# A change to a kernel

A Trainium2 kernel in Tile. Each change is traced through the code before it is run; then its result is given, and at the end why.

## The inputs

From the reference program:

~~~python
D_MODEL = 2048
BATCH = 1
SEQ = 256
DEPTH = 2
SSM_EXPAND = 2
D_INNER = SSM_EXPAND * D_MODEL
SSM_HEAD_DIM = 64
SSM_HEADS = D_INNER // SSM_HEAD_DIM
SSM_GROUPS = 8
SSM_STATE = 128
CONV_WIDTH = 4
CHUNK = 256
GN = SSM_GROUPS * SSM_STATE
CONV_DIM = D_INNER + 2 * GN
IN_PROJ_DIM = D_INNER + CONV_DIM + SSM_HEADS
N_Q_HEADS = 32
N_KV_HEADS = 4
HEAD_DIM = 64
WINDOW = 128
BLOCK = 128
KV_DIM = N_KV_HEADS * HEAD_DIM
D_FF = -(-8 * D_MODEL // (3 * 256)) * 256
N_A_LAYERS = DEPTH // 2
N_B_LAYERS = DEPTH - N_A_LAYERS
EPS = 1e-6
kernel_name = "yoco_ssd_swa_sink_alibi_sandwich"
_drawn_inputs = setup_inputs
def setup_inputs(seed: int = 0) -> dict:
    key = jax.random.key(seed)
    ks = jax.random.split(key, 20)
    f32 = jnp.float32
    nA, nB = N_A_LAYERS, N_B_LAYERS
    def normal(k, shape, scale):
        return jax.random.normal(k, shape, f32) * scale
    x = jax.random.normal(ks[0], (BATCH, SEQ, D_MODEL), f32)
    norm_w = 1.0 + normal(ks[1], (DEPTH, 4, D_MODEL), 0.02)
    ssm_w_in = normal(ks[2], (nA, D_MODEL, IN_PROJ_DIM), D_MODEL ** -0.5)
    ssm_conv_w = normal(ks[3], (nA, CONV_WIDTH, CONV_DIM), CONV_WIDTH ** -0.5)
    ssm_conv_b = normal(ks[4], (nA, CONV_DIM), 0.01)
    dt0 = jnp.exp(jax.random.uniform(ks[5], (nA, SSM_HEADS), f32, np.log(1e-3), np.log(1e-1)))
    ssm_dt_bias = dt0 + jnp.log(-jnp.expm1(-dt0))
    ssm_A_log = jnp.log(jax.random.uniform(ks[6], (nA, SSM_HEADS), f32, 1.0, 16.0))
    ssm_D = 1.0 + normal(ks[7], (nA, SSM_HEADS), 0.02)
    ssm_norm_w = 1.0 + normal(ks[8], (nA, D_INNER), 0.02)
    ssm_w_out = normal(ks[9], (nA, D_INNER, D_MODEL), D_INNER ** -0.5)
    kv_norm_w = 1.0 + normal(ks[10], (D_MODEL,), 0.02)
    w_kv = normal(ks[11], (D_MODEL, 2 * KV_DIM), D_MODEL ** -0.5)
    attn_w_q = normal(ks[12], (nB, D_MODEL, N_Q_HEADS * HEAD_DIM), D_MODEL ** -0.5)
    attn_sinks = normal(ks[13], (nB, N_Q_HEADS), 0.5)
    attn_w_o = normal(ks[14], (nB, N_Q_HEADS * HEAD_DIM, D_MODEL), (N_Q_HEADS * HEAD_DIM) ** -0.5)
    ffn_w_gate = normal(ks[15], (DEPTH, D_MODEL, D_FF), D_MODEL ** -0.5)
    ffn_w_up = normal(ks[16], (DEPTH, D_MODEL, D_FF), D_MODEL ** -0.5)
    ffn_w_down = normal(ks[17], (DEPTH, D_FF, D_MODEL), D_FF ** -0.5)
    return {"x": x, "norm_w": norm_w,
            "ssm_w_in": ssm_w_in, "ssm_conv_w": ssm_conv_w, "ssm_conv_b": ssm_conv_b,
            "ssm_dt_bias": ssm_dt_bias, "ssm_A_log": ssm_A_log, "ssm_D": ssm_D,
            "ssm_norm_w": ssm_norm_w, "ssm_w_out": ssm_w_out,
            "kv_norm_w": kv_norm_w, "w_kv": w_kv,
            "attn_w_q": attn_w_q, "attn_sinks": attn_sinks, "attn_w_o": attn_w_o,
            "ffn_w_gate": ffn_w_gate, "ffn_w_up": ffn_w_up, "ffn_w_down": ffn_w_down}
def setup_inputs(seed=0):
    import zlib
    import numpy as np
    out = dict(_drawn_inputs(seed))
    spreads = {}
    factors = {'ssm_conv_b': 3.985,
     'ssm_D': 4.529,
     'ssm_norm_w': 2.796,
     'kv_norm_w': 4.181,
     'attn_sinks': 6.683}
    for name, (base, spread) in spreads.items():
        noise = np.random.default_rng([zlib.crc32(name.encode()), seed]).standard_normal(out[name].shape)
        drawn = base * np.exp(spread * noise) if base else spread * noise
        out[name] = __import__('jax').numpy.asarray(drawn.astype(out[name].dtype))
    for name, factor in factors.items():
        out[name] = (out[name] * factor).astype(out[name].dtype)
    return out
~~~

## The kernel

This version passes the check below. Parts that the changes do not touch are left out, as marked.

~~~python
from contextlib import ExitStack
import concourse.bass as bass
import concourse.tile as tile
from concourse import mybir
from concourse.masks import make_identity
from concourse._compat import with_exitstack
F32 = mybir.dt.float32
F32R = mybir.dt.float32r
AF = mybir.ActivationFunctionType
ALU = mybir.AluOpType
AX = mybir.AxisListType
P = 128
T = 256
NT = 2
D = 2048
KD = D // P
DI = 4096
NG = 8
FF = 5632
KF = FF // P
EPS = 1e-6
NH = 64
CW = 512
HW = CW // 2
SUB = 2
RAWB = 5
CVB = 4
SPAIRS = 3
def both(*pairs):
    return [(c, i) for i in pairs for c in "AB"]
def pair_order(kts, npairs, lead, each, last_a):
    rest = range(npairs, kts // SUB)
    a_ = [("A", i) for i in rest]
    b_ = [("B", i) for i in rest]
    n = lead + each * npairs
    na = len(a_) - last_a
    subs = a_[:na] + b_[: n - na]
    seq = subs[:lead]
    for i in range(npairs):
        seq += [("M", i)] + subs[lead + each * i : lead + each * (i + 1)]
    return seq + [("E", 0)] + a_[na:] + b_[n - na :]
UNIT = both(3) + [("M", 0)] + both(4) + [("M", 1)] + both(5) + [("M", 2), ("E", 0)] + both(6, 7)
DOWN = [pair_order(KF, 6, 8, 3, 4), pair_order(KF, 8, 2, 2, 4)]
WOUT = [pair_order(DI // P, 3, 13, 3, 2), pair_order(DI // P, 6, 2, 2, 3)]
class Weights:
    def __init__(self, nc, pool, specs, scaled, raw_ahead=RAWB - 1, cv_ahead=CVB - 1):
        self.nc, self.pool, self.specs, self.scaled = nc, pool, specs, scaled
        self.raw_ahead, self.cv_ahead = raw_ahead, cv_ahead
        self.subs, self.first = [], {}
        for i, (key, ap) in enumerate(specs):
            if isinstance(ap, tuple):
                if ap[0] == "b":
                    for part in ("a", "g", "13", "24"):
                        self.subs.append((i, part, SUB, CW, key + part))
                continue
            a = ap.shape[1]
            n = ap.shape[2]
            per = (SUB * CW) // n
            for s in range(0, a, per):
                self.first.setdefault(key, len(self.subs))
                self.subs.append((i, s, per, n, key))
        self.raw = []
        self.cv = []
        self.pin = lambda ins: ins
        self.pos = 0
    def _load(self, upto):
        while len(self.raw) < min(upto, len(self.specs)):
            key, ap = self.specs[len(self.raw)]
            if isinstance(ap, tuple):
                t = self.pool.tile([P, 2, CW], F32, tag="raw", name="raw", bufs=RAWB)
                for k in range(2):
                    self.nc.sync.dma_start(t[:, k : k + 1, :], ap[1 + k])
            else:
                _, a, n = ap.shape
                t = self.pool.tile([P, a, n], F32, tag="raw", name="raw", bufs=RAWB)
                self.nc.sync.dma_start(t[:], ap)
            self.raw.append(t)
    def _mixed(self, i, part):
        ta, tb = self.raw[i - 1], self.raw[i]
        return {"a": lambda: ta[:], "g": lambda: tb[:, 0:1, :], "13": lambda: self.t13[:],
                "24": lambda: self.t24[:]}[part]()
    def _sums(self, i):
        ta, tb = self.raw[i - 1], self.raw[i]
        t13, t24 = [self.spool.tile([P, 2, CW], F32, tag="t%d" % n, name="t%d" % n) for n in (13, 24)]
        self.t13, self.t24 = t13, t24
        for o, p, q in ((t13[:], ta[:], tb[:, 1:2, :].broadcast_to([P, 2, CW])),
                        (t24[:, 0, :], t13[:, 0, :], ta[:, 1, :]),
                        (t24[:, 1, :], t24[:, 0, :], tb[:, 0, :])):
            self.keep(self.nc.vector.tensor_tensor(o, p, q, ALU.add))
    def _convert(self, upto):
        nc = self.nc
        while len(self.cv) < min(upto, len(self.subs)):
            i, s, per, n, key = self.subs[len(self.cv)]
            self._load(i + 1)
            if isinstance(s, str):
                src = self._mixed(i, s)
                per = src.shape[1]
            else:
                src = self.raw[i][:, s : s + per, :]
            hi = self.pool.tile([P, per, n], F32R, tag="whi", name="whi", bufs=CVB)
            lo = self.pool.tile([P, per, n], F32R, tag="wlo", name="wlo", bufs=CVB)
            if key in self.scaled:
                k0 = per * (len(self.cv) - self.first[key])
                for k in range(per):
                    f = self.scaled[key][:, k0 + k : k0 + k + 1]
                    nc.scalar.activation(hi[:, k, :], src[:, k, :], AF.Copy, scale=f)
                    nc.vector.scalar_tensor_tensor(lo[:, k, :], src[:, k, :], f, hi[:, k, :].bitcast(F32),
                                                   ALU.mult, ALU.subtract)
            else:
                self.pin(nc.scalar.copy(hi[:], src))
                self.pin(nc.vector.tensor_tensor(lo[:], src, hi[:].bitcast(F32), ALU.subtract))
            if s == "g":
                self._sums(i)
            self.cv.append((hi, lo))
    def start(self):
        self._load(1 + self.raw_ahead)
    def next(self, key):
        i, s, per, n, k = self.subs[self.pos]
        assert k == key, (k, key)
        self._load(i + 1)
        self._convert(self.pos + 1)
        self._load(i + 1 + self.raw_ahead)
        self._convert(self.pos + 1 + self.cv_ahead)
        r = self.cv[self.pos]
        self.cv[self.pos] = None
        self.pos += 1
        return r[0], r[1], s, per
@with_exitstack
def tile_yoco(ctx: ExitStack, tc: tile.TileContext, a: dict):
# ... lines 130 to 134 left out
    def wap(w, k0, nk, n0, nn):
        return w.rearrange("(kt p) n -> p kt n", p=P)[:, k0 : k0 + nk, n0 : n0 + nn]
    specs = []
    scaled = {}
    def add(key, w, kts, n0, nn=CW):
        nk = SUB * CW // nn
        for k in range(0, kts, nk):
            specs.append((key, wap(w, k, nk, n0, nn)))
    def add2(key, w, kts, n0):
        for i in range(2):
            add("%s_%d" % (key, i), w, kts, n0 + HW * i, HW)
    for half in range(2):
        if half == 0:
            for k in range(0, KD, 4):
                for i in range(2):
                    specs.append(("B0", wap(w_in, k, 4, 8192 + HW * i, HW)))
            specs.append(("dt", wap(w_in, 0, KD, 10240, 64)))
        else:
            add2("B1", w_in, KD, 8192 + CW)
        add2("C%d" % half, w_in, KD, 9216 + CW * half)
# ... lines 155 to 157 left out
    def add_pairs(key, order, *blocks):
        (wa, ca), (wb, cb) = blocks
        for kind, i in order:
            e, o = SUB * i, SUB * i + 1
            if kind == "M":
                specs.append((key + "M", ("a", wap(wa, e, 1, ca, CW), wap(wb, o, 1, cb, CW))))
                specs.append((key + "M", ("b", wap(wa, o, 1, ca, CW), wap(wb, e, 1, cb, CW))))
            elif kind != "E":
                w, c = blocks["AB".index(kind)]
                specs.append((key + kind, wap(w, e, SUB, c, CW)))
    for p in range(2):
        wo = a["ssm_w_out"][0]
        add_pairs("wout_%d" % p, WOUT[p], (wo, 2 * CW * p), (wo, 2 * CW * p + CW))
    def add_ffn(l):
        wg, wu = a["ffn_w_gate"][l], a["ffn_w_up"][l]
        for u in range(FF // CW):
            if u == 0:
                add("gate%d_%d" % (l, u), wg, KD, CW * u)
                add("up%d_%d" % (l, u), wu, KD, CW * u)
                continue
            add_pairs("unit%d_%d" % (l, u), UNIT, (wg, CW * u), (wu, CW * u))
        wd = a["ffn_w_down"][l]
        for p in range(2):
            add_pairs("down%d_%d" % (l, p), DOWN[p], (wd, 2 * CW * p), (wd, 2 * CW * p + CW))
    add_ffn(0)
    add("kv", a["w_kv"], KD, 0)
# ... lines 184 to 188 left out
    cpool = ctx.enter_context(tc.tile_pool(name="cpool", bufs=1))
    wpool = ctx.enter_context(tc.tile_pool(name="wpool", bufs=1))
    xtpool = ctx.enter_context(tc.tile_pool(name="xtpool", bufs=1))
    psum = ctx.enter_context(tc.tile_pool(name="psum", bufs=8, space=bass.MemoryType.PSUM))
    dram = ctx.enter_context(tc.tile_pool(name="dram", bufs=1, space=bass.MemoryType.DRAM))
    W = Weights(nc, wpool, specs, scaled)
    W.keep = tc.keep_in_program_order
    def bank():
        return psum.tile([P, CW], F32, tag="bank", name="bank")
    ident = cpool.tile([P, P], F32, tag="ident", name="ident")
    make_identity(nc, ident[:])
    neghalf = cpool.tile([P, 1], F32, tag="neghalf", name="neghalf")
    nc.gpsimd.memset(neghalf[:], -0.5)
    def rstd_of(pool, parts, n):
        ms = pool.tile([P, 1], F32, tag="ms", name="ms", bufs=4)
        if parts.shape[1] > 1:
            nc.vector.tensor_reduce(ms[:], parts, AX.X, ALU.add)
            nc.vector.tensor_scalar(ms[:], ms[:], 1.0 / n, EPS, ALU.mult, ALU.add)
        else:
            nc.vector.tensor_scalar(ms[:], parts, 1.0 / n, EPS, ALU.mult, ALU.add)
        rs = pool.tile([P, 1], F32, tag="rs", name="rs", bufs=4)
        nc.gpsimd.tensor_tensor(rs[:], ms[:], neghalf[:], ALU.pow)
        return rs
    def new_xt(pool=xtpool):
        xx = pool.tile([P, KD, 2, T], F32R, tag="xx", name="xx")
        return xx[:, :, 0, :], xx[:, :, 1, :], xx
    def split_bank(dh, dl, src):
        nc.scalar.copy(dh, src)
        nc.vector.tensor_tensor(dl, src, dh.bitcast(F32), ALU.subtract)
    def rstd_last(pool, pre, ss):
        ms = pool.tile([P, 1], F32, tag="ms", name="ms", bufs=4)
        nc.vector.tensor_scalar(ms[:], ss, 1.0 / D, pre, ALU.mult, ALU.add)
        rs = pool.tile([P, 1], F32, tag="rs", name="rs", bufs=4)
        nc.gpsimd.tensor_tensor(rs[:], ms[:], neghalf[:], ALU.pow)
        return rs
    def norm_stats(pool, h, t):
        ss = pool.tile([P, 4], F32, tag="ss", name="ss", bufs=4)
        for c in range(4):
            hs = h[:, t, CW * c : CW * (c + 1)]
            junk = pool.tile([P, CW], mybir.dt.bfloat16, tag="junk", name="junk", bufs=1)
            nc.scalar.activation(junk[:], hs, AF.Square, accum_out=ss[:, c : c + 1])
        return rstd_of(pool, ss[:], D)
    def to_xt(src, t, c, g, xt):
        xh, xl, _ = xt
# ... lines 233 to 246 left out
    def load_g(pool, vec, tag):
        g = pool.tile([P, D], F32, tag=tag, name=tag)
        nc.sync.dma_start(g[:], vec.rearrange("(o n) -> o n", o=1).broadcast_to([P, D]))
        return g
    gt = cpool.tile([P, 2, 4, KD], F32, tag="gt", name="gt")
    gkv = cpool.tile([P, KD], F32, tag="gkv", name="gkv")
# ... lines 253 to 255 left out
    ones_pp = cpool.tile([P, P], F32, tag="ones_pp", name="ones_pp")
    nc.gpsimd.memset(ones_pp[:], 1.0)
    def bb_mm(o, wh, wl, xx, kt, kts):
        def both():
            nc.tensor.matmul(o, wh, xx[:, kt, :, :].rearrange("p a t -> p (a t)"), start=(kt == 0),
                             stop=(kt == kts - 1))
        if kt == 0:
            both()
        nc.tensor.matmul(o[:, :T], wl, xx[:, kt, 0, :], start=False, stop=False)
        if kt:
            both()
    def b_form(key, xt, kts, hook=None, pre=None):
        xx = xt[2]
# ... lines 269 to 272 left out
        while k0 < kts:
            if pre is not None and k0:
                pre(k0)
            hi, lo, _, per = W.next(key)
# ... lines 277 to 285 left out
    def fold(o, bk):
        for ct in range(2):
            nc.scalar.copy(o[:, ct, :], bk[ct][:, T:])
            nc.vector.tensor_tensor(o[:, ct, :], bk[ct][:, :T], o[:, ct, :], ALU.add)
    def a_form(key, xt, kts, n0=0, nn=CW, hook=None):
        xh, xl = xt[:2]
        bk = [bank() for _ in range(NT)]
        k0 = 0
        while k0 < kts:
            hi, lo, _, per = W.next(key)
            for kk in range(per):
                a_mm(bk, xh, xl, hi, lo, kk, k0 + kk, kts, n0, nn)
            k0 += per
            if hook is not None:
                hook()
        return bk
    def a_mm(bk, xh, xl, hi, lo, kk, kt, kts, n0, nn, ts=range(NT)):
        for t in ts:
            o = bk[t][:, :nn]
            sh = xh[:, kt, P * t : P * (t + 1)]
            sl = xl[:, kt, P * t : P * (t + 1)]
            wh = hi[:, kk, n0 : n0 + nn]
            wl = lo[:, kk, n0 : n0 + nn]
            nc.tensor.matmul(o, sh, wh, start=(kt == 0), stop=False)
            nc.tensor.matmul(o, sh, wl, start=False, stop=False)
            nc.tensor.matmul(o, sl, wh, start=False, stop=(kt == kts - 1))
    def mixed_x(x, i, o, tmp):
        y = tmp[:, 0, :].rearrange("p (k t) -> p k t", k=2)
        f = tmp[:, 1, :].rearrange("p (n t) -> p n t", n=4)
        ks = slice(SUB * i, SUB * i + 2)
        nc.vector.tensor_tensor(y, x[0][:, ks, :].bitcast(F32), x[1][:, ks, :].bitcast(F32), ALU.add)
        e0, e1, o0, o1 = y[:, 0, :P], y[:, 0, P:], y[:, 1, :P], y[:, 1, P:]
        for n, p, q in ((1, e1, o1), (3, e0, e1), (2, e0, f[:, 1, :]), (0, o0, f[:, 2, :])):
            nc.vector.tensor_tensor(f[:, n, :], p, q, ALU.subtract)
        split_bank(o[:, :, 0, :], o[:, :, 1, :], f)
    class Pairs:
        OUT = ("p2", "p4", "p3", "u1")
        def __init__(self, key, order, x, forms):
            self.key, self.x, self.forms = key, x, forms
            self.bk, self.count = {}, {}
            n = {k: sum(kind == k for kind, _ in order) for k in "ABM"}
            self.total = {"p%d" % i: n["M"] for i in range(1, 8)}
            self.total["u1"] = 0
            for k, names in (("A", ("p2", "p4")), ("B", ("p3", "u1"))):
                for name in names:
                    self.total[name] += SUB * n[k]
        def mm(self, name, s, wh, wl):
            if name not in self.bk:
                self.bk[name] = bank()
            n = self.count[name] = self.count.get(name, 0) + 1
            o = self.bk[name][:]
            nc.tensor.matmul(o, s[0], wh, start=(n == 1), stop=False)
            nc.tensor.matmul(o, s[0], wl, start=False, stop=False)
            nc.tensor.matmul(o, s[1], wh, start=False, stop=(n == self.total[name]))
        def raw(self, kt, t):
            ts = slice(P * t, P * (t + 1))
            return self.x[0][:, kt, ts], self.x[1][:, kt, ts]
        def rest(self, kind, i, hi, lo, ts=range(NT)):
            names = ("p2", "p4") if kind == "A" else ("p3", "u1")
            for n in range(SUB):
                for t in ts:
                    self.mm(names[t], self.raw(SUB * i + n, t), hi[:, n, :], lo[:, n, :])
        def item(self, item, terms):
            kind, i = item
            bk, key = self.bk, self.key
            if kind == "M":
                e, o = SUB * i, SUB * i + 1
                fm = [(f[:, 0, :], f[:, 1, :]) for f in (self.forms(i)[:, n] for n in range(4))]
                for part, prods in (("a", (("p1", self.raw(e, 0)), ("p3", fm[0]))),
                                    ("g", (("p2", self.raw(o, 0)),)),
                                    ("13", (("p5", fm[1]), ("p7", fm[3]))),
                                    ("24", (("p6", fm[2]), ("p4", self.raw(o, 1))))):
                    hi, lo, _, _ = W.next(key + "M" + part)
                    for n, (name, sx) in enumerate(prods):
                        self.mm(name, sx, hi[:, n, :], lo[:, n, :])
            elif kind == "E":
                g0, g1, u0, u1 = terms
                nc.scalar.copy(g0, bk["p1"][:])
                nc.vector.tensor_tensor(u0, bk["p6"][:], g0, ALU.subtract)
                nc.vector.tensor_tensor(g1, bk["p7"][:], u0, ALU.subtract)
                nc.vector.tensor_tensor(u0, bk["p5"][:], u0, ALU.add)
                nc.vector.tensor_tensor(u1, u0, bk["p7"][:], ALU.subtract)
            else:
                hi, lo, _, _ = W.next(key + kind)
                self.rest(kind, i, hi, lo)
    class Stage:
        def __init__(self, key, orders, x):
            self.key, self.orders, self.x = key, orders, x
            self.fx = None
            self.n = 0
            self.pairs(0)
        def pairs(self, p):
            self.pp = Pairs("%s_%d" % (self.key, p), self.orders[p], self.x, lambda i: self.fx[:, i])
        def step(self, item, todo, terms):
            self.pp.item(item, terms)
            if todo and item[0] in "AB":
                f = todo.pop(0)
                if f is not None:
                    f()
        def head(self, n, todo):
            for item in self.orders[0][:n]:
                self.step(item, todo, None)
            self.n = n
        def out(self, c, t):
            return self.pp.bk[Pairs.OUT[2 * c + t]][:]
        def run(self, mix, dp, close, todo, lag):
            fx = self.fx = xtpool.tile([P, 8, 4, 2, P], F32R, tag="xx", name="fx")
            res = dp.tile([P, 2, NT, CW], F32, tag="res", name="res")
            nfx = 0
            def make(i):
                mixed_x(self.x, i, fx[:, i], dp.tile([P, 2, CW], F32, tag="yf", name="yf"))
            def whole(c, t):
                nc.vector.tensor_tensor(self.out(c, t), self.out(c, t), terms[2 * c + t], ALU.add)
            def keep(c):
                for t in range(NT):
                    mix.squares(self.out(c, t), c, t)
                    mix.post(res[:, c, t, :], self.out(c, t), c)
            for p in range(2):
# ... lines 404 to 412 left out
                for n, item in enumerate(order):
# ... lines 414 to 418 left out
                    if item[0] == "E":
                        if p == 0:
                            terms = [res[:, c, t, :] for c in range(2) for t in range(NT)]
                        else:
                            yf = dp.tile([P, 2, CW], F32, tag="yf", name="terms")
# ... lines 424 to 444 left out
            def products(t):
                for (kind, i), (hi, lo, _, _) in held:
                    self.pp.rest(kind, i, hi, lo, ts=(t,))
                with tc.high_priority():
                    whole(1, t)
            mix.last([self.pp.bk[name] for name in Pairs.OUT[2:]], products)
            return mix
    xt = new_xt()
    ipool = tc.tile_pool(name="init", bufs=1, side="right")
# ... lines 454 to 456 left out
    def load_x(c):
        xc = ip.tile([P, NT, CW], F32, tag="x0", name="x0", bufs=4)
        nc.sync.dma_start(xc[:], x.rearrange("(t p) d -> p t d", p=P)[:, :, CW * c : CW * (c + 1)])
        x0.append(xc)
# ... lines 461 to 464 left out
    def warm(n):
        pw = bank()
        for _ in range(n):
            nc.tensor.matmul(pw[:, :P], ones_pp[:], ones_pp[:], start=True, stop=True)
# ... lines 469 to 484 left out
        W.cv_ahead, W.pin = 1, pin
# ... lines 486 to 506 left out
        W.cv_ahead, W.pin = CVB - 1, lambda ins: ins
        return bk
    ss0 = [ip.tile([P, 4], F32, tag="ss0", name="ss0", bufs=2) for _ in range(NT)]
    def first_squares(c):
        for t in range(NT):
            junk = ip.tile([P, CW], mybir.dt.bfloat16, tag="junk", name="junk", bufs=1)
            tc.keep_in_program_order(nc.scalar.activation(junk[:], x0[c][:, t, :], AF.Square,
                                                          accum_out=ss0[t][:, c : c + 1]))
    rr0 = ip.tile([P, T], F32, tag="rr0", name="rr0")
    rs0 = []
    def first_rstd():
        for t in range(NT):
            rs0.append(rstd_of(ip, ss0[t][:], D))
    def first_row():
        pr = bank()
        for t in range(NT):
            dg = ip.tile([P, P], F32, tag="dg0", name="dg0", bufs=2)
            nc.vector.tensor_scalar(dg[:], ident[:], rs0[t][:, 0:1], None, ALU.mult)
            nc.tensor.matmul(pr[:, P * t : P * (t + 1)], ones_pp[:], dg[:], start=True, stop=True)
        nc.vector.tensor_copy(rr0[:], pr[:, :T])
    def renorm(c):
        ks = slice(4 * c, 4 * c + 4)
        y = ip.tile([P, 4, T], F32, tag="x0", name="y0", bufs=4)
        pin(nc.vector.tensor_tensor(y[:], xr[0][:, ks, :].bitcast(F32), xr[1][:, ks, :].bitcast(F32), ALU.add))
        nc.vector.tensor_tensor(y[:], y[:], rr0[:].unsqueeze(1).broadcast_to([P, 4, T]), ALU.mult)
        split_bank(xt[0][:, ks, :], xt[1][:, ks, :], y[:])
    warm(18)
    first = (xr, rr0, first_unit, first_squares, first_rstd, first_row, renorm)
    def open_y():
        nc.sync.dma_start(gkv[:], a["kv_norm_wt"])
        ipool.__exit__(None, None, None)
        yp = tc.tile_pool(name="ypool", bufs=1, side="right")
        pool = yp.__enter__()
        yh = pool.tile([P, DI // P, T], F32R, tag="yh", name="yh")
        yl = pool.tile([P, DI // P, T], F32R, tag="yl", name="yl")
        return yp, yh, yl
    ssd = tc.tile_pool(name="ssd", bufs=1)
# ... lines 544 to 548 left out
    hpool = ctx.enter_context(tc.tile_pool(name="hpool", bufs=1))
    hd = dram.tile([P, NT, D], F32, tag="hd", name="hd")
    h = []
    def open_h():
        pool = tc.tile_pool(name="hres", bufs=1)
        h[:] = [pool, pool.__enter__().tile([P, NT, D], F32, tag="h", name="h")]
        return h[1]
    def spill_h():
        for t in range(NT):
            nc.gpsimd.dma_start(hd[:, t, :], h[1][:, t, :])
        h[0].__exit__(None, None, None)
    def fetch_h(src=None):
        ht = open_h()
        for t in range(NT):
            nc.gpsimd.dma_start(ht[:, t, :], hd[:, t, :] if src is None else src[P * t : P * (t + 1), :])
    class Mix:
        def __init__(self, layer, which):
            self.gpost = load_g(hpool, norm_w[layer, which], "gpost")
            self.ss = [hpool.tile([P, 4], F32, tag="mss%d" % t, name="mss", bufs=2) for t in range(NT)]
            self.banks = [None] * 4
            self.rs = [None, None]
        def squares(self, src, c, t):
            junk = hpool.tile([P, CW], mybir.dt.bfloat16, tag="junk", name="junk", bufs=1)
            nc.scalar.activation(junk[:], src, AF.Square, accum_out=self.ss[t][:, c : c + 1])
        def post(self, o, src, c):
            return nc.vector.tensor_tensor(o, src, self.gpost[:, CW * c : CW * (c + 1)], ALU.mult)
        def done(self, bk, c):
            for t in range(NT):
                self.squares(bk[t][:], c, t)
                self.post(bk[t][:], bk[t][:], c)
            self.banks[c] = bk
        def sums(self):
            self.pre = []
            for t in range(NT):
                p0 = hpool.tile([P, 1], F32, tag="pre%d" % t, name="pre", bufs=2)
                nc.vector.tensor_reduce(p0[:], self.ss[t][:, 0:3], AX.X, ALU.add)
                nc.vector.tensor_scalar(p0[:], p0[:], 1.0 / D, EPS, ALU.mult, ALU.add)
                self.pre.append(p0)
        def last(self, bk, products):
            for t in range(NT):
                products(t)
                with tc.high_priority():
                    self.squares(bk[t][:], 3, t)
                    self.rs[t] = rstd_last(hpool, self.pre[t][:, 0:1], self.ss[t][:, 3:4])
                tc.keep_in_program_order(self.post(bk[t][:], bk[t][:], 3))
            self.banks[3] = bk
    def mix_stage(key, xt, kts, layer, which, hook=None, lag=2):
        xh, xl = xt[:2]
        mix = Mix(layer, which)
        for c in range(3):
            mix.done(a_form("%s%d" % (key, c), xt, kts, hook=hook if c == 0 else None), c)
        mix.sums()
        bk = [bank() for _ in range(NT)]
        nsub = kts // SUB
        held = []
        for s in range(nsub):
            hi, lo, _, per = W.next("%s%d" % (key, 3))
            if s < nsub - lag:
                for kk in range(per):
                    a_mm(bk, xh, xl, hi, lo, kk, SUB * s + kk, kts, 0, CW)
            else:
                held.append((hi, lo, s, per))
        def products(t):
            for hi, lo, s, per in held:
                for kk in range(per):
                    a_mm(bk, xh, xl, hi, lo, kk, SUB * s + kk, kts, 0, CW, ts=(t,))
        mix.last(bk, products)
        return mix
    def add_residual(mix, t, c):
        hs = h[1][:, t, CW * c : CW * (c + 1)]
        nc.vector.scalar_tensor_tensor(hs, mix.banks[c][t][:], mix.rs[t][:, 0:1], hs, ALU.mult, ALU.add)
    def a_first(key, mix, g, xt):
        xh, xl = xt[:2]
        done = [0, 0]
        def update(c, t):
            while done[t] < min(c + 1, 4):
                add_residual(mix, t, done[t])
                done[t] += 1
        def step(c, t):
            with tc.high_priority():
                update(c, t)
                to_xt(h[1][:, t, CW * c : CW * (c + 1)], t, c, g, xt)
                update(c + 1, t)
        bk = []
        def prod(c, t, subs):
            if len(bk) == t:
                bk.append(bank())
            for n, (hi, lo, _, per) in enumerate(subs):
                for kk in range(per):
                    a_mm(bk, xh, xl, hi, lo, kk, 4 * c + SUB * n + kk, KD, 0, CW, ts=(t,))
# ... lines 639 to 650 left out
    def row_factor():
        return [norm_stats(hpool, h[1], t) for t in range(NT)]
    def to_row(pool, rs):
        pr = bank()
        for t in range(NT):
            dg = pool.tile([P, P], F32, tag="dg", name="dg", bufs=1)
            nc.vector.tensor_scalar(dg[:], ident[:], rs[t][:, 0:1], None, ALU.mult)
            nc.tensor.matmul(pr[:, P * t : P * (t + 1)], ones_pp[:], dg[:], start=True, stop=True)
        rr = pool.tile([P, T], F32, tag="rr", name="rr")
        nc.vector.tensor_copy(rr[:], pr[:, :T])
        return rr
    def by_row(o, src, rr):
        nc.vector.tensor_tensor(o.rearrange("p (c t) -> p c t", c=2), src.rearrange("p (c t) -> p c t", c=2),
                                rr[:].unsqueeze(1).broadcast_to([P, 2, T]), ALU.mult)
    def ffn(layer, mix):
        xt = new_xt()
        xh, xl, _ = xt
        with tc.tile_pool(name="ffn%d" % layer, bufs=1, side="right") as fp:
            hid = [fp.tile([P, KF, T], F32R, tag=n, name=n) for n in ("hh", "hl")]
            spool = tc.tile_pool(name="mixed%d" % layer, bufs=1, side="right")
            scr = hpool.tile([P, 2 * NT, CW], F32, tag="gpost", name="scr")
            todo = []
            def hook():
                if todo:
                    f = todo.pop(0)
                    if f is not None:
                        f()
            def store_half(u, t):
                pt = bank()
                for k in range(4):
                    nc.tensor.transpose(pt[:, P * k : P * (k + 1)], scr[:, NT + t, P * k : P * (k + 1)], ident[:])
                ts = slice(P * t, P * (t + 1))
                ks = slice(4 * u, 4 * u + 4)
                split_bank(hid[0][:, ks, ts], hid[1][:, ks, ts], pt[:].rearrange("p (k t) -> p k t", k=4))
            def store(u):
                for t in range(NT):
                    store_half(u, t)
            def unit(u):
                pp = Pairs("unit%d_%d" % (layer, u), UNIT, xt, lambda i: sx[:, i])
                terms = [scr[:, 0, :], scr[:, 1, :], vh[:, 0, :], vh[:, 1, :]]
                stores = []
                for n, item in enumerate(UNIT):
                    pp.item(item, terms)
                    if item[0] == "E":
                        stores = [0, 1]
                    elif stores and item[0] == "B":
                        store_half(u - 1, stores.pop(0))
                for name, part in zip(Pairs.OUT, terms):
                    nc.vector.tensor_tensor(part, pp.bk[name][:], part, ALU.add)
                for t in range(NT):
                    nc.scalar.activation(scr[:, t, :], scr[:, t, :], AF.Silu, scale=rs[t][:, 0:1])
                for t in range(NT):
                    nc.vector.scalar_tensor_tensor(scr[:, NT + t, :], vh[:, t, :], rs[t][:, 0:1], scr[:, t, :],
                                                   ALU.mult, ALU.mult)
            rs = None
            for u in range(FF // CW):
                if u:
                    unit(u)
                    continue
                gb = a_first("gate%d_%d" % (layer, u), mix, gt[:, layer, 2, :], xt)
                rs = row_factor()
                spill_h()
                sp = spool.__enter__()
                W.spool = sp
                sx = sp.tile([P, SPAIRS, 4, 2, P], F32R, tag="sx", name="sx")
                vh = sp.tile([P, 2, CW], F32, tag="vh", name="vh")
                for i in range(SPAIRS):
                    todo += [None, lambda i=i: mixed_x(xt, i, sx[:, i], sp.tile([P, 2, CW], F32, tag="t13", name="yf"))]
                for t in range(NT):
                    nc.scalar.activation(scr[:, t, :], gb[t][:], AF.Silu, scale=rs[t][:, 0:1])
                ub = a_form("up%d_%d" % (layer, u), xt, KD, hook=hook)
                for t in range(NT):
                    nc.vector.scalar_tensor_tensor(scr[:, NT + t, :], ub[t][:], rs[t][:, 0:1], scr[:, t, :],
                                                   ALU.mult, ALU.mult)
            spool.__exit__(None, None, None)
            spool = tc.tile_pool(name="down%d" % layer, bufs=1, side="right")
            W.spool = dp = spool.__enter__()
            todo += [None, lambda: store(FF // CW - 1)]
            def close():
                spool.__exit__(None, None, None)
                fetch_h()
            mix = Stage("down%d" % layer, DOWN, hid).run(Mix(layer, 3), dp, close, todo, 2 if layer == 0 else CVB)
            return mix
    spool = tc.tile_pool(name="wout", bufs=1, side="right")
    W.spool = dp = spool.__enter__()
    def close():
        spool.__exit__(None, None, None)
        fetch_h(x)
    mix = wout.run(Mix(0, 1), dp, close, [], 2)
    ypool.__exit__(None, None, None)
    mix = ffn(0, mix)
    with tc.tile_pool(name="attn", bufs=1, side="right") as ap:
        xt = new_xt()
# ... lines 744 to 749 left out
    for t in range(NT):
        for c in (3, 0, 1, 2):
            cs = slice(CW * c, CW * (c + 1))
            if c == 3 and t == NT - 1:
                tmp = hpool.tile([P, 2 * NT, CW], F32, tag="gpost", name="tmp")[:, 0, :]
                nc.scalar.activation(tmp, mix.banks[c][t][:], AF.Copy, scale=mix.rs[t][:, 0:1])
                nc.gpsimd.tensor_tensor(h[1][:, t, cs], h[1][:, t, cs], tmp, ALU.add)
                nc.scalar.dma_start(out[P * t : P * (t + 1), cs], h[1][:, t, cs])
            else:
                add_residual(mix, t, c)
                nc.sync.dma_start(out[P * t : P * (t + 1), cs], h[1][:, t, cs])
    h[0].__exit__(None, None, None)
def ssd_layer(tc, a, sp, dram, bank, W, xt, open_y, ident, neghalf, b_form, ones_pp, first,
# ... lines 763 to 765 left out
    convw = sp.tile([P, 48, 4], F32, tag="convw", name="convw")
    nc.sync.dma_start(convw[:], a["conv_wt"])
    convb = sp.tile([P, 48], F32, tag="convb", name="convb")
    nc.sync.dma_start(convb[:], a["conv_bt"])
    nw = sp.tile([P, 32], F32, tag="nw", name="nw")
    nc.sync.dma_start(nw[:], a["ssm_norm_wt"])
    dch = sp.tile([P, 32], F32, tag="dch", name="dch")
    nc.sync.dma_start(dch[:], a["ssm_D_ct"])
    dtb = sp.tile([NH, 1], F32, tag="dtb", name="dtb")
    nc.sync.dma_start(dtb[:], a["ssm_dt_bias"].rearrange("o h -> h o"))
    alog = sp.tile([NH, 1], F32, tag="alog", name="alog")
    nc.sync.dma_start(alog[:], a["ssm_A_log"].rearrange("o h -> h o"))
    scr = [sp.tile([NH, 3, T], F32, tag="m", name="scr", bufs=4) for _ in range(3)]
    ecst, ones = scr[0][:, 0, :], scr[0][:, 1, :]
    nc.gpsimd.memset(ecst, 2.718281828459045)
    nc.gpsimd.memset(ones, 1.0)
    cmask = sp.tile([P, 384], F32, tag="cmask", name="cmask")
    nc.gpsimd.memset(cmask[:], 1.0)
    for c0 in (0, 256):
        nc.gpsimd.affine_select(cmask[:, c0 : c0 + P], cmask[:, c0 : c0 + P], [[1, P]],
                                ALU.is_ge, 0.0, base=0, channel_multiplier=-1)
    spots = {"d0": scr[0][:, 2, :], "d1": scr[1][:, 0, :], "d2": scr[1][:, 1, :],
             "d3": scr[1][:, 2, :], "d4": scr[2][:, 0, :]}
    sm = spots.get
    aneg = sp.tile([NH, 1], F32, tag="aneg", name="aneg")
    raw, e, dt, cum = sm("d0"), sm("d2"), sm("d4"), sm("d0")
    cumd = dram.tile([NH, T], F32, tag="cumd", name="cumd")
    cumT = sp.tile([P, NT, NH], F32, tag="cumT", name="cumT")
    dtT = sp.tile([P, NT, NH], F32, tag="dtT", name="dtT")
    def dt_prod():
        dps = bank()
        hi, lo, _, per = W.next("dt")
        for kt in range(KD):
            bb_mm(dps[:NH, :], hi[:, kt, :], lo[:, kt, :], xr[2], kt, KD)
        nc.gpsimd.tensor_tensor(aneg[:], ecst[:, 0:1], alog[:], ALU.pow)
        nc.vector.tensor_scalar(aneg[:], aneg[:], -1.0, None, ALU.mult)
        nc.scalar.copy(raw, dps[:NH, T:])
        nc.vector.tensor_tensor(raw, raw, dps[:NH, :T], ALU.add)
    def dt_exp():
        nc.vector.tensor_tensor(raw, raw, rr0[:NH, :], ALU.mult)
        nc.vector.tensor_scalar(raw, raw, dtb[:, 0:1], None, ALU.add)
        na = sm("d1")
        nc.vector.tensor_scalar(na, raw, -1.0, None, ALU.mult)
        nc.vector.tensor_tensor(na, na, raw, ALU.min)
        tc.keep_in_program_order(nc.gpsimd.tensor_tensor(e, ecst, na, ALU.pow))
    def softplus_cumsum():
        den = sm("d1")
# ... lines 813 to 823 left out
        nc.vector.scalar_tensor_tensor(pl, pl, 1.0, s, ALU.add, ALU.mult)
        nc.vector.tensor_scalar(raw, raw, 0.0, None, ALU.max)
        nc.vector.scalar_tensor_tensor(dt, pl, 2.0, raw, ALU.mult, ALU.add)
        da = sm("d1")
        nc.vector.tensor_scalar(da, dt, aneg[:, 0:1], None, ALU.mult)
        nc.vector.tensor_tensor_scan(cum, ones, da, 0.0, ALU.mult, ALU.add)
        nc.gpsimd.dma_start(cumd[:], cum)
    def dt_tok():
        tp = bank()
        for t in range(NT):
            tr = nc.tensor.transpose(tp[:, NH * t : NH * (t + 1)], cum[:, P * t : P * (t + 1)], ident[:NH, :NH])
            tc.keep_in_program_order(tr)
            nc.tensor.transpose(tp[:, P + NH * t : P + NH * (t + 1)], dt[:, P * t : P * (t + 1)], ident[:NH, :NH])
        nc.vector.tensor_copy(cumT[:].rearrange("p t h -> p (t h)"), tp[:, 0:P])
        nc.vector.tensor_copy(dtT[:].rearrange("p t h -> p (t h)"), tp[:, P : 2 * P])
    def taps(xc, i, ct0, rr=None):
# ... lines 840 to 842 left out
        for c in range(2):
            src = xc[:, 2 * i + c, :]
            acc = sp.tile([P, T], F32, tag="acc", name="acc", bufs=3)
# ... lines 846 to 852 left out
    def new_xc():
        return sp.tile([P, 4, T], F32, tag="xc", name="xc", bufs=3)
    def conv(xin, key, ct0, rr=None, later=None):
        xc = new_xc()
        for i in range(2):
            bk = b_form("%s_%d" % (key, i), xin, KD, hook=hook)
            fold(xc[:, 2 * i : 2 * i + 2, :], bk)
            if later is not None:
                later.append(lambda i=i: taps(xc, i, ct0, rr))
            else:
                taps(xc, i, ct0, rr)
        return xc
    def make_cb(bb, cc, cbs):
        for gi in range(4):
            pc = bank()
            nc.tensor.matmul(pc[:, 0:T], bb[:, gi, 0:P], cc[:, gi, :], start=True, stop=True)
            nc.tensor.matmul(pc[:, T : T + P], bb[:, gi, P:T], cc[:, gi, P:T], start=True, stop=True)
            cb = sp.tile([P, 384], F32, tag="cb%d" % gi, name="cb")
            nc.vector.tensor_tensor(cb[:], pc[:, :384], cmask[:], ALU.mult)
            cbs.append(cb)
    def decay_rows(g, h2):
        crow = sp.tile([P, 2, T], F32, tag="crow", name="crow", bufs=2)
        h0 = 8 * g + 2 * h2
        nc.sync.dma_start(crow[:], cumd[h0 : h0 + 2, :].rearrange("(o h) t -> o h t", o=1)
                          .broadcast_to([P, 2, T]))
        return crow
    def decay(g, h2, crow, cb):
        m = sp.tile([P, 2, 384], F32, tag="m", name="m", bufs=4)
        for q in range(2):
            hd = 8 * g + 2 * h2 + q
            nc.vector.tensor_scalar(m[:, q, 0:T], crow[:, q, :], cumT[:, 0, hd : hd + 1], 0.0,
                                    ALU.subtract, ALU.min)
            nc.vector.tensor_scalar(m[:, q, T:384], crow[:, q, P:T], cumT[:, 1, hd : hd + 1], 0.0,
                                    ALU.subtract, ALU.min)
        nc.scalar.activation(m[:], m[:], AF.Exp)
        nc.vector.tensor_tensor(m[:], m[:], cb[:].unsqueeze(1).broadcast_to([P, 2, 384]), ALU.mult)
        return m
    def x_tok(g, xc):
        xdt = []
        for t in range(NT):
            pt = bank()
            for ct in range(4):
                nc.tensor.transpose(pt[:, P * ct : P * (ct + 1)], xc[:, ct, P * t : P * (t + 1)], ident[:])
            q = sp.tile([P, 8, 64], F32, tag="xdt", name="xdt", bufs=4)
            nc.vector.tensor_tensor(q[:], pt[:].rearrange("p (h c) -> p h c", h=8),
                                    dtT[:, t, 8 * g : 8 * g + 8].unsqueeze(2).broadcast_to([P, 8, 64]), ALU.mult)
            xdt.append(q)
        return xdt
# ... lines 901 to 913 left out
    def y_gate(g, yb, y, zs):
        for ct in range(4):
            nc.vector.scalar_tensor_tensor(y[:, ct, :], y[:, ct, :], dch[:, 4 * g + ct : 4 * g + ct + 1],
                                           yb[ct // 2][:, T * (ct % 2) : T * (ct % 2 + 1)], ALU.mult, ALU.add)
        nc.vector.tensor_tensor(y[:], y[:], zs[:], ALU.mult)
        nc.scalar.activation(zs[:], y[:], AF.Square)
        nc.gpsimd.tensor_tensor(zs[:, 0:2, :], zs[:, 0:2, :], zs[:, 2:4, :], ALU.add)
        nc.gpsimd.tensor_tensor(zs[:, 0, :], zs[:, 0, :], zs[:, 1, :], ALU.add)
    def y_rstd(zs):
        pr = bank()
        for t in range(NT):
            nc.tensor.matmul(pr[:, t : t + 1], zs[:, 0, P * t : P * (t + 1)], ones_pp[:, 0:1], start=True, stop=True)
        ms = sp.tile([P, NT], F32, tag="yms", name="yms", bufs=2)
        nc.vector.tensor_scalar(ms[:], pr[:, 0:NT], 1.0 / 512, EPS, ALU.mult, ALU.add)
        rs = sp.tile([P, NT], F32, tag="yrs", name="yrs", bufs=2)
        nc.gpsimd.tensor_tensor(rs[:], ms[:], neghalf[:, 0:1].broadcast_to([P, NT]), ALU.pow)
        dg = sp.tile([P, NT, P], F32, tag="ydg", name="ydg", bufs=1)
        for t in range(NT):
            nc.vector.tensor_scalar(dg[:, t, :], ident[:], rs[:, t : t + 1], None, ALU.mult)
        return dg
    def y_store(g, y, dg, yh, yl):
        pr = bank()
        nc.tensor.matmul(pr[:, 0:T], ones_pp[:], dg[:].rearrange("p t c -> p (t c)"), start=True, stop=True)
        for ct in range(4):
            nc.vector.scalar_tensor_tensor(y[:, ct, :], y[:, ct, :], nw[:, 4 * g + ct : 4 * g + ct + 1],
                                           pr[:, 0:T], ALU.mult, ALU.mult)
        dh = yh[:, 4 * g : 4 * g + 4, :]
        nc.scalar.copy(dh, y[:])
        nc.vector.tensor_tensor(yl[:, 4 * g : 4 * g + 4, :], y[:], dh.bitcast(F32), ALU.subtract)
    queue = []
    def hook():
        if queue:
            f = queue.pop(0)
            if f is not None:
                f()
    cbs = []
    prev = None
    for g in range(NG):
# ... lines 952 to 980 left out
        def ahead(g, h2, rows):
            if h2 < 4:
                rows.append(decay_rows(g, h2))
        def d0(g=g, rows=rows):
            ahead(g, 0, rows)
            ahead(g, 1, rows)
        def dk(h2, g=g, st=st, cbs=cbs, rows=rows):
            st["m"].append(decay(g, h2, rows[h2], cbs[g % 4]))
            ahead(g, h2 + 2, rows)
# ... lines 990 to 993 left out
        zs = sp.tile([P, 4, T], F32, tag="z", name="z", bufs=2)
# ... lines 995 to 1003 left out
        def s1(g=g, xc=xc, st=st):
            st["x"] = x_tok(g, xc)
        def s2(st=st):
            st["y"] = y_prod(st["m"], st["x"])
        def s3(g=g, st=st, xc=xc, zs=zs):
            y_gate(g, st["y"], xc, zs)
        def s4(st=st, zs=zs):
            st["dg"] = y_rstd(zs)
        def s5(g=g, st=st, xc=xc):
            y_store(g, xc, st["dg"], yh, yl)
# ... lines 1014 to 1018 left out
def attention(tc, a, ap, bank, W, xt, ident, b_form, split_bank, kvb, rs, rr, by_row, fold):
    nc = tc.nc
    HQ = 32
    BIG = 1.0e30
    dm = ap.tile([P, 384], F32, tag="dm", name="dm")
# ... lines 1024 to 1028 left out
    sk = ap.tile([P, HQ], F32, tag="sk", name="sk")
    nc.sync.dma_start(sk[:], a["attn_sinks"].broadcast_to([P, HQ]))
    nsk = ap.tile([P, HQ], F32, tag="nsk", name="nsk")
    nc.vector.tensor_scalar(nsk[:], sk[:], -1.0, None, ALU.mult)
    kd = ap.tile([P, 4, T], F32, tag="kd", name="kd")
    v = ap.tile([P, NT, T], F32, tag="v", name="v")
    kk = ap.tile([P, NT, 4, 2, 64], F32, tag="kk", name="kk")
# ... lines 1036 to 1040 left out
    def k_rows():
        for t in range(NT):
            pt = bank()
            for j in range(4):
                nc.tensor.transpose(pt[:, P * j : P * (j + 1)],
                                    kk[:, t, j, :, :].rearrange("p a c -> p (a c)"), ident[:])
            nc.vector.tensor_copy(kd[:, :, P * t : P * (t + 1)], pt[:].rearrange("p (j t) -> p j t", j=4))
    oh = ap.tile([P, KD, T], F32R, tag="oh", name="oh")
    ol = ap.tile([P, KD, T], F32R, tag="ol", name="ol")
    def scores(j, i, qt, st):
# ... lines 1051 to 1057 left out
        lg = ap.tile([P, 2, 384], F32, tag="lg", name="lg", bufs=4)
        mx = ap.tile([P, 2, 3], F32, tag="mx", name="mx", bufs=3)
# ... lines 1060 to 1066 left out
        nm = ap.tile([P, 2, 2], F32, tag="nm", name="nm", bufs=3)
        nc.vector.scalar_tensor_tensor(nm[:], mx[:, :, 0:2], -0.125, nskb, ALU.mult, ALU.min)
        es = ap.tile([P, 2, 2], F32, tag="es", name="es", bufs=3)
        nc.vector.tensor_tensor(es[:], nm[:], skb, ALU.add)
        dn = ap.tile([P, 2, 2], F32, tag="dn", name="dn", bufs=3)
# ... lines 1072 to 1082 left out
    def pv_rows(i, st):
        lg = st[i]
        pt = ap.tile([P, 2, 384], F32, tag="pt", name="pt", bufs=3)
        for q in range(2):
            pp = bank()
            for b in range(3):
                nc.tensor.transpose(pp[:, P * b : P * (b + 1)], lg[:, q, P * b : P * (b + 1)], ident[:])
            nc.scalar.copy(pt[:, q, :], pp[:, :384])
        return pt
# ... lines 1092 to 1107 left out
    def pv(j, i, st):
        if st is not None:
            pt = pv_rows(i, st)
        if ready:
            pv_prod(*ready.pop())
        if st is not None:
            ready.append((j, i, st, pt))
    queue = [lambda: None, k_rows]
    def hook():
        if queue:
            queue.pop(0)()
    lag = [lambda: None, lambda: None]
    for j in range(4):
        qt = ap.tile([P, 4, T], F32, tag="qt", name="qt", bufs=2)
# ... lines 1122 to 1127 left out
        def sc(i, j=j, st=st, qt=qt):
            return lambda: scores(j, i, qt, st)
        def pf(i, j=j, st=st):
            return lambda: pv(j, i, st)
# ... lines 1132 to 1136 left out
    def hook2():
        hook()
        hook()
    return (oh, ol), hook2
_INS = ["x", "norm_w", "ssm_w_in", "ssm_dt_bias", "ssm_A_log", "ssm_w_out",
        "w_kv", "attn_w_q", "attn_sinks", "attn_w_o", "ffn_w_gate", "ffn_w_up", "ffn_w_down"]
def kernel(**inputs):
# ... lines 1144 to 1149 left out
    data = {n: _np.ascontiguousarray(inputs[n]) for n in _INS}
# ... lines 1151 to 1160 left out
    for name, arr in data.items():
        arrays[f"in_{name}_dram"] = arr
        args[name] = nc.dram_tensor(f"in_{name}_dram", arr.shape, _mybir.dt.from_np(arr.dtype),
                                    kind="ExternalInput").ap()
    args["out"] = nc.dram_tensor("out_0_dram", (1, T, D), F32, kind="ExternalOutput").ap()
# ... lines 1166 to 1170 left out
~~~

## The check

Each version is built for the chip and then run in the instruction-level simulator with its race detector on. The run must end, and the outputs must be finite and agree with the reference within bounds. A version can fail by a data race, a semaphore race, a deadlock, NaN or inf, wrong values, a read of memory that it has not written, or a refusal by the build. The simulator fills memory that was never written with NaN and refuses most reads of bytes that still belong to an earlier tile. Tile gives a tile its slot at its first write; tiles of one tag take their slots in the order in which the code first writes them, while other ready work may be reordered; a deadlock over slots is found when the kernel is built. The race detector takes semaphore waits and drains, with what follows from them, as order. Queue order serves between TensorE's matmuls and transposes, except in the row-tile case below; on another engine it does not order a compute instruction's write after an earlier compute instruction's read, whatever the distance. It also counts as data races, when nothing orders them, two engines on one PSUM bank and 32-partition quadrant, reads included; two matmuls from different row tiles of one tiling mode into one bank and quadrant; and two Pool instructions in which different Q7 cores both read or both write the same 16 partitions, the cores being counted from each operand's start partition. A wait on an engine's compute instruction covers its earlier compute instructions. Most reads of SBUF or PSUM bytes last written under another tensor's name are refused, padding included.

## Change 1, to the kernel above

~~~diff
--- before.py
+++ after.py
@@ -25,7 +25,7 @@
 SUB = 2
 RAWB = 5
 CVB = 4
-SPAIRS = 3
+SPAIRS = 4
 def both(*pairs):
     return [(c, i) for i in pairs for c in "AB"]
 def pair_order(kts, npairs, lead, each, last_a):
@@ -39,7 +39,7 @@
     for i in range(npairs):
         seq += [("M", i)] + subs[lead + each * i : lead + each * (i + 1)]
     return seq + [("E", 0)] + a_[na:] + b_[n - na :]
-UNIT = both(3) + [("M", 0)] + both(4) + [("M", 1)] + both(5) + [("M", 2), ("E", 0)] + both(6, 7)
+UNIT = both(4) + [("M", 0)] + both(5) + [("M", 1), ("A", 6), ("M", 2), ("B", 6), ("M", 3), ("E", 0)] + both(7)
 DOWN = [pair_order(KF, 6, 8, 3, 4), pair_order(KF, 8, 2, 2, 4)]
 WOUT = [pair_order(DI // P, 3, 13, 3, 2), pair_order(DI // P, 6, 2, 2, 3)]
 class Weights:
@@ -60,6 +60,8 @@
                 self.first.setdefault(key, len(self.subs))
                 self.subs.append((i, s, per, n, key))
         self.raw = []
+        self.by_dma = set()
+        self.t13s = []
         self.cv = []
         self.pin = lambda ins: ins
         self.pos = 0
@@ -70,6 +72,8 @@
                 t = self.pool.tile([P, 2, CW], F32, tag="raw", name="raw", bufs=RAWB)
                 for k in range(2):
                     self.nc.sync.dma_start(t[:, k : k + 1, :], ap[1 + k])
+                if ap[0] == "b" and key in self.by_dma:
+                    self._first_sums(len(self.raw))
             else:
                 _, a, n = ap.shape
                 t = self.pool.tile([P, a, n], F32, tag="raw", name="raw", bufs=RAWB)
@@ -79,13 +83,23 @@
         ta, tb = self.raw[i - 1], self.raw[i]
         return {"a": lambda: ta[:], "g": lambda: tb[:, 0:1, :], "13": lambda: self.t13[:],
                 "24": lambda: self.t24[:]}[part]()
+    def _first_sums(self, i):
+        (_, ge, uo), (_, _, ue) = self.specs[i - 1][1], self.specs[i][1]
+        t13 = self.spool.tile([P, 2, CW], F32, tag="t13", name="t13")
+        for k, ap in enumerate((ge, uo)):
+            self.nc.gpsimd.dma_start(t13[:, k : k + 1, :], ap)
+        self.nc.gpsimd.dma_start(t13[:], ue.broadcast_to([P, 2, CW]), accum_op=ALU.add)
+        self.t13s.append(t13)
     def _sums(self, i):
         ta, tb = self.raw[i - 1], self.raw[i]
-        t13, t24 = [self.spool.tile([P, 2, CW], F32, tag="t%d" % n, name="t%d" % n) for n in (13, 24)]
+        if self.specs[i][0] in self.by_dma:
+            t13 = self.t13s.pop(0)
+        else:
+            t13 = self.spool.tile([P, 2, CW], F32, tag="t13", name="t13")
+            self.keep(self.nc.vector.tensor_tensor(t13[:], ta[:], tb[:, 1:2, :].broadcast_to([P, 2, CW]), ALU.add))
+        t24 = self.spool.tile([P, 2, CW], F32, tag="t24", name="t24")
         self.t13, self.t24 = t13, t24
-        for o, p, q in ((t13[:], ta[:], tb[:, 1:2, :].broadcast_to([P, 2, CW])),
-                        (t24[:, 0, :], t13[:, 0, :], ta[:, 1, :]),
-                        (t24[:, 1, :], t24[:, 0, :], tb[:, 0, :])):
+        for o, p, q in ((t24[:, 0, :], t13[:, 0, :], ta[:, 1, :]), (t24[:, 1, :], t24[:, 0, :], tb[:, 0, :])):
             self.keep(self.nc.vector.tensor_tensor(o, p, q, ALU.add))
     def _convert(self, upto):
         nc = self.nc
@@ -193,6 +207,7 @@
     dram = ctx.enter_context(tc.tile_pool(name="dram", bufs=1, space=bass.MemoryType.DRAM))
     W = Weights(nc, wpool, specs, scaled)
     W.keep = tc.keep_in_program_order
+    W.by_dma = {"unit%d_%dM" % (l, u) for l in range(2) for u in range(1, FF // CW)}
     def bank():
         return psum.tile([P, CW], F32, tag="bank", name="bank")
     ident = cpool.tile([P, P], F32, tag="ident", name="ident")
@@ -686,14 +701,14 @@
                 for t in range(NT):
                     store_half(u, t)
             def unit(u):
-                pp = Pairs("unit%d_%d" % (layer, u), UNIT, xt, lambda i: sx[:, i])
+                pp = Pairs("unit%d_%d" % (layer, u), UNIT, xt, lambda i: sxs[i])
                 terms = [scr[:, 0, :], scr[:, 1, :], vh[:, 0, :], vh[:, 1, :]]
                 stores = []
                 for n, item in enumerate(UNIT):
                     pp.item(item, terms)
                     if item[0] == "E":
                         stores = [0, 1]
-                    elif stores and item[0] == "B":
+                    elif stores:
                         store_half(u - 1, stores.pop(0))
                 for name, part in zip(Pairs.OUT, terms):
                     nc.vector.tensor_tensor(part, pp.bk[name][:], part, ALU.add)
@@ -712,10 +727,13 @@
                 spill_h()
                 sp = spool.__enter__()
                 W.spool = sp
-                sx = sp.tile([P, SPAIRS, 4, 2, P], F32R, tag="sx", name="sx")
+                sx = sp.tile([P, SPAIRS - 1, 4, 2, P], F32R, tag="sx", name="sx")
+                sxs = [sx[:, i] for i in range(SPAIRS - 1)]
+                sxs.append(hid[0][:, KF - 4 : KF, :].rearrange("p k t -> p (k t)")
+                           .rearrange("p (a n t) -> p n a t", a=2, n=4))
                 vh = sp.tile([P, 2, CW], F32, tag="vh", name="vh")
                 for i in range(SPAIRS):
-                    todo += [None, lambda i=i: mixed_x(xt, i, sx[:, i], sp.tile([P, 2, CW], F32, tag="t13", name="yf"))]
+                    todo += [None, lambda i=i: mixed_x(xt, i, sxs[i], sp.tile([P, 2, CW], F32, tag="t24", name="yf"))]
                 for t in range(NT):
                     nc.scalar.activation(scr[:, t, :], gb[t][:], AF.Silu, scale=rs[t][:, 0:1])
                 ub = a_form("up%d_%d" % (layer, u), xt, KD, hook=hook)
~~~

### Trace

1. Hunks in order.
- `SPAIRS` goes from 3 to 4.
- `UNIT` gains a fourth "M" item; the A/B pairs are now 4 to 7.
- `by_dma` and `t13s` are new state.
- `_load` calls `_first_sums` at the "b" spec of a `by_dma` key.
- `_first_sums` allocates a `t13` tile from `self.spool`, then issues two plain GpSimd DMAs and one accumulating DMA into it. `_sums` pops that tile.
- `by_dma` holds `unit{l}_{u}M` for u = 1..10.
- `Pairs` takes its forms from `sxs`.
- `store_half` now follows any item after "E".
- `sx` keeps 3 pairs, the fourth form lies in `hid[0][:, 40:44, :]`, and the `yf` scratch moves to tag `t24`.

2. Spec order of a unit. `UNIT` is A4, B4, M0, A5, B5, M1, A6, M2, B6, M3, E, A7, B7. Each M gives an "a" and a "b" spec, and E gives none. Indices within the unit:
- 0 A4, 1 B4, 2 M0a, 3 M0b
- 4 A5, 5 B5, 6 M1a, 7 M1b
- 8 A6, 9 M2a, 10 M2b, 11 B6
- 12 M3a, 13 M3b, 14 A7, 15 B7

The subs are 0 A4, 1 B4, 2-5 M0 (a, g, 13, 24), 6 A5, 7 B5, 8-11 M1, 12 A6, 13-16 M2, 17 B6, 18-21 M3, 22 A7, 23 B7. An M sub carries the index of its "b" spec. Pairs 0-3 by M and 4-7 by A and B cover the 16 k-tiles once each.

3. Does `W.spool` point at the open pool when unit 1's M0b is loaded? `next` loads `upto = i + 1 + raw_ahead = i + 5`. M0b is index 3, so it is loaded when the current spec i is at least -1, the last `up` spec of unit 0. `W.spool = sp` stands before `a_form("up…")`, so the pool is the right one. The four `yf` lambdas fill the 8 hooks of that `a_form`, and `yf` no longer uses `t13`.

4. The last loads of the pool: M3b of unit 10 is loaded inside `unit(10)`, before `spool.__exit__`. The `down` keys are not in `by_dma`.

5. Operands of `_first_sums`. The "a" spec is `(wa e, wb o)` and the "b" spec is `(wa o, wb e)`, so `ge, uo, ue` match `ta[:, 0]`, `ta[:, 1]` and `tb[:, 1]`. The sum equals the old one. The Trainium skill, "DMA: Bandwidth & Descriptors", ties accumulation to GpSimd-issued DMAs and allows a source that repeats. It also requires an accumulating DMA to wait for earlier writes of its bytes. Both plain DMAs write the same tile first, which Tile tracks as a dependency on that tile.

6. How many `t13` tiles are live at once? The tile is `self.spool.tile([P, 2, CW], F32, tag="t13", name="t13")` with no `bufs`, and the pool is `mixed%d` with `bufs=1`: one slot. Tile k is first written by the DMA in `_load`. Its last read is the conversion of sub "13" of pair k, by `nc.scalar.copy(hi[:], src)` and the vector subtract. Conversion runs `upto = pos + 1 + 3`, so sub s is converted at `next` with pos = s - 3.

7. Program order, trip by trip.
- `t13`(M0) is written at the last `up` sub (pos -1). Sub 4 is converted at pos 1.
- `t13`(M1) needs i + 5 > 7, so i = 3, which is pos 2. That comes after the read at pos 1, so the slot is free in program order.
- `t13`(M2) needs i + 5 > 10, so i ≥ 6. The first such `next` is pos 8 (M1 "a", i = 7), with upto 12. Sub 10 (M1 "13") was converted at pos 7. `_convert` at pos 7 reaches sub 10 and loads only up to i + 1 = 8. Free again.
- `t13`(M3) needs i + 5 > 13, so i ≥ 9. Pos 12 (A6) has i = 8, upto 13, which stops at index 12. Pos 13 has i = 10 and loads it. Sub 15 (M2 "13") was converted at pos 12.
- The next unit's M0b is index 19 and needs i ≥ 15, pos 23. Sub 20 was converted at pos 17.

Each write follows the previous tile's last read in the code, so one slot serves with no cycle. `_sums` for M2 runs at the conversion of sub 14 (pos 11), after the load at pos 8. For M3 it runs at sub 19 (pos 16), after pos 13. For M0 it runs at sub 3 (pos 0), and for M1 at sub 9 (pos 6). `t13s` is never empty at a pop.

8. Tag `t24` and `yf`. The `yf` tiles are written at hooks 2, 4, 6 and 8 of the `up` loop. The eighth hook follows `next` at pos -1, whose `_convert` reaches sub 2 (M0 "a"). `_sums` first runs at sub 3, at pos 0, after the last `mixed_x`. The single slot passes from `yf` to `t24` in code order.

9. The form inside `hid[0]`. `hid[0][:, 40:44, :]` is 4 × 256 = 1024 contiguous elements, viewed as a=2, n=4, t=128, the shape of `sx[:, i]`. It is F32R like `sx` and written by `split_bank` under the name `hh`, before M3 of unit 1 reads it. Who overwrites it? `store_half(u, t)` writes `ks = 4u..4u+4`, and 40:44 is u = 10. Inside `unit(u)` the stores are for u - 1 ≤ 9. `store(10)` comes from `todo` in the `down` stage, after M3 of unit 10, and Tile orders that write after the matmul reads of the tile. `store_half(10, 0)` and `(10, 1)` together rewrite all of 40:44. The early `down` items for p = 0 come from `pair_order(44, 6, 8, 3, 4)` and begin A6, A7, k-tiles 12-15, well away from 40:44. `run` is partly left out.

10. Stores. After E come A7 and B7, which give `store_half(u-1, 0)` and `(u-1, 1)`. Both read `scr[:, NT + t]` before the closing `scalar_tensor_tensor` rewrites it, and E writes only `scr[:, 0:2]` and `vh`.

11. PSUM, 8 slots. A4 opens p2 and p4, B4 opens p3 and u1, and M0 adds p1, p5, p7 and p6: 8 banks. E reads p1, p5, p6 and p7 last, which frees four banks before `store_half` calls `bank()`. Counts: p2 = 4 + 2·4 = 12, from 4 M matmul groups and 4 A items × 2. p3 = 12 likewise, u1 = 8 and p1 = 4. `start` is set at n == 1 for each name, one bank apiece.

12. Space. `sx` stays at 3 pairs, and tags `t13`, `t24` and `vh` keep their shapes: no growth. `raw` lookahead is unchanged: at pos 13, upto 15 loads specs up to 14 while spec 9 is still read until sub 14's `_sums` at pos 11, already past. The live specs are 10-14, five slots, equal to `RAWB`.

13. Neighbours on GpSimd. The new DMAs share the queue with `spill_h` and the `pow` of `row_factor`, which come earlier and wait on nothing after them. The removed vector add takes only its own waits with it; `t24` still waits on `t13`, `ta` and `tb`.

14. Weighing. No slot cycle, unwritten read or wrong sum appears on the printed lines. The riskiest new access is the accumulating DMA into the single `t13` slot. It is closed by `_load(i + 1 + self.raw_ahead)` reaching each "b" spec one `next` after the prior "13" conversion. The remaining risk is a build refusal of the broadcast accumulate. The forecast is a pass.

Verdict before the run: it passes the check (chance of passing: 72 in 100).

### Result

The version passed the check. It also gave the right result on a Trainium2 chip.

## Why change 1 passed

A near version read memory that it had not written, or went out of bounds:

~~~text
RuntimeError: Attempt to read data for sbuf tensor hh_6676 (id: 1000) accessed memory that's potentially conflicting with
  - terms_6512 (line 438, id: 969)
~~~

From that version to this one:

~~~diff
--- before.py
+++ after.py
@@ -709,5 +709,5 @@
                     if item[0] == "E":
                         stores = [0, 1]
-                    elif stores and item[0] == "B":
+                    elif stores:
                         store_half(u - 1, stores.pop(0))
                 for name, part in zip(Pairs.OUT, terms):
~~~

`UNIT` now has only two items after `("E", 0)`: `("A", 7)` and `("B", 7)`. `stores = [0, 1]` needs two calls of `store_half(u - 1, …)` per unit, one for each token half of `hid[0]` and `hid[1]`. `elif stores:` gives both, after A7 and after B7.

The near version kept `elif stores and item[0] == "B":`. The old order, ending in `both(6, 7)`, protected that line with two "B" items after "E". With `both(7)` there is one, so only t = 0 is stored. Columns 128 to 255 of k-tiles 0 to 39 (u - 1 = 0 to 9) are never written under `hh` or `hl`. Only `store(FF // CW - 1)` still writes both halves.

`DOWN[0]` begins with ("A", 6), whose matmuls read `self.raw(12, 1)`, that is `hh` at k-tile 12, columns 128 to 255. This is likely the read refused; the message names no instruction. It names `hh_6676` against `terms_6512`, likely the `terms` tile of the earlier `wout` stage, whose bytes remained there.

The deciding rule comes from the check: most reads of SBUF or PSUM bytes last written under another tensor's name are refused. The count of stores comes from the code. The near version on a chip: not run.

The trace in hindsight. The forecast was right. Step 10 decided it: A7 and B7 give both `store_half` calls. Step 14 named the `t13` accumulate as riskiest, while the near version broke at the store condition. Step 14 is false in "one `next` after the prior "13" conversion": that holds for M1 (conversion at pos 1, load at pos 2), M2 (7, 8) and M3 (12, 13), but the next unit's M0b loads at pos 23, six after pos 17. Step 12 is false in counting spec 10 as live at pos 13: its last reads are sub 14's conversion and `_sums` at pos 11, so only specs 11 to 14 are still to be read, four of the five `raw` slots. Step 9 rested partly on the left-out `run`; step 5 assumed Tile orders the accumulate after the plain DMAs. The result settles that order for the race detector, and the build accepted the broadcast accumulate.

To carry over. When a change reorders a schedule list such as `UNIT`, recount the items that trigger deferred work keyed on item kind, and check that every queued store (`stores = [0, 1]`) is popped before the loop ends.
